# A change to a kernel

A Trainium2 kernel in Tile. Each change is traced through the code before it is run; then its result is given, and at the end why.

## The inputs

From the reference program:

~~~python
D_MODEL = 1024
BATCH = 1
SEQ = 256
DEPTH = 2
PLE_DIM = 256
D_FF = 2816
D_RNN = D_MODEL
RNN_BLOCKS = 16
RNN_BW = D_RNN // RNN_BLOCKS
CONV_W = 4
RG_C = 8.0
N_HEADS = 8
HEAD_DIM = 128
D_ATTN = N_HEADS * HEAD_DIM
Q_BLOCK = 128
N_IN = 2 * D_RNN + 3 * D_ATTN + N_HEADS + 2 * D_MODEL
EPS = 1e-6
GRID_W = 64
CTX_LEN = 256
CONV_WIDTH = 31
CONV_PAD = (CONV_WIDTH - 1) // 2
N_Q_HEADS = 16
N_KV_HEADS = 4
HEAD_DIM_2 = 64
WINDOW = 128
BLOCK = 128
ROPE_BASE = 10000.0
NORM_EPS = 1e-6
N_MOD = 9
N_CONV_LAYERS = (DEPTH + 1) // 2
N_ATTN_LAYERS = DEPTH // 2
Q_DIM = N_Q_HEADS * HEAD_DIM_2
KV_DIM = N_KV_HEADS * HEAD_DIM_2
_drawn_inputs = setup_inputs
def setup_inputs(seed=0):
    out = dict(first_inputs(seed))
    for name, value in second_inputs(seed + 1).items():
        if name != "x":
            out[name + "_2"] = value
    return out
def setup_inputs(seed=0):
    import zlib
    import numpy as np
    out = dict(_drawn_inputs(seed))
    spreads = {}
    factors = {'merge_b': 8.0,
     'rg_ba': 24.613,
     'rg_bx': 8.0,
     'q_norm': 5.802,
     'k_norm': 6.455,
     'ple_norm': 4.62,
     'ple_b_gate': 8.0,
     'conv_pw1_b_2': 8.0,
     'conv_dw_b_2': 5.441,
     'conv_ln_g_2': 2.688,
     'conv_ln_b_2': 7.131,
     'conv_pw2_b_2': 4.57,
     'attn_sink_2': 8.0}
    for name, (base, spread) in spreads.items():
        noise = np.random.default_rng([zlib.crc32(name.encode()), seed]).standard_normal(out[name].shape)
        drawn = base * np.exp(spread * noise) if base else spread * noise
        out[name] = __import__('jax').numpy.asarray(drawn.astype(out[name].dtype))
    for name, factor in factors.items():
        out[name] = (out[name] * factor).astype(out[name].dtype)
    return out
~~~

## The kernel

This version passes the check below. Parts that the changes do not touch are left out, as marked.

~~~python
import math
from contextlib import ExitStack, nullcontext
import numpy as np
import concourse.bass as bass
from concourse import mybir
from concourse._compat import with_exitstack
F32 = mybir.dt.float32
F32R = mybir.dt.float32r
BF16 = mybir.dt.bfloat16
AF = mybir.ActivationFunctionType
ALU = mybir.AluOpType
AX = mybir.AxisListType
PSUM = bass.MemoryType.PSUM
P = 128
D = 1024
KT = 8
S = 256
FF = 2816
FT = 22
EPS = 1e-6
NEG = -1.0e30
# ... lines 22 to 40 stand in the diff
NBIG = 13
ULEN = S + 2 * CPAD
_VSPEC = []
for _l in range(2):
    _VSPEC += [
        (f"ffn1_norm{_l}", 8), (f"mix_norm{_l}", 8), (f"merge_b{_l}", 16), (f"conv_w{_l}", 32),
        (f"conv_b{_l}", 8), (f"rg_ba{_l}", 8), (f"rg_bx{_l}", 8), (f"q_norm{_l}", 1),
        (f"k_norm{_l}", 1), (f"f_b{_l}", 1), (f"ffn2_norm{_l}", 8), (f"ple_norm{_l}", 8),
        (f"ple_b{_l}", 8),
    ]
_VSPEC += [("lam", 16), ("final_norm", 8), ("final_g", 8), ("c", 8), ("c_ctx", 8)]
_VSPEC += [(f"norm_g{_l}", 24) for _l in range(2)]
_VSPEC += [("pw1_b", 16), ("dw_w", 248), ("dw_b", 8), ("ln_g", 8), ("ln_b", 8), ("pw2_b", 8), ("sink", 16)]
# ... lines 54 to 60 left out
_CSPEC = [("ident", 128), ("tri", 128), ("triT", 128), ("sel", 32), ("oneh", 8), ("rot", 128), ("cos", 256), ("sin", 256)]
# ... lines 62 to 66 left out
def _constants():
# ... lines 68 to 82 left out
    inv = (10000.0 ** (-(np.arange(16, dtype=np.float32)) / np.float32(16))).astype(np.float32)
# ... lines 84 to 141 left out
        for nm, src_i, src_o in (("a", "ffn1_w_in", "ffn1_w_out"), ("b", "ffn2_w_in", "ffn2_w_out")):
            out[f"fi_{nm}{l}"] = _lay_ffin(a[src_i][l])
            out[f"fo_{nm}{l}"] = _lay_ffout(a[src_o][l])
        for nm, src_i, src_o in (("c", "ffn1_wi_2", "ffn1_wo_2"), ("d", "ffn2_wi_2", "ffn2_wo_2")):
# ... lines 146 to 155 left out
        for j, nm in enumerate(("rg_wa", "rg_wx")):
# ... lines 157 to 180 left out
def tile_body(ctx, tc, I, out, stop=None, dbg=None):
    nc = tc.nc
    V, A, G, T = nc.vector, nc.scalar, nc.gpsimd, nc.tensor
    cp = ctx.enter_context(tc.tile_pool(name="cp", bufs=1))
    wp = ctx.enter_context(tc.tile_pool(name="wp", bufs=WB))
    big = ctx.enter_context(tc.tile_pool(name="big", bufs=NBIG))
    tp = ctx.enter_context(tc.tile_pool(name="tp", bufs=2))
    sp = ctx.enter_context(tc.tile_pool(name="sp", bufs=8))
    pm = ctx.enter_context(tc.tile_pool(name="pm", bufs=4, space=PSUM))
    pst = ctx.enter_context(tc.tile_pool(name="pst", bufs=3, space=PSUM))
    pad = ctx.enter_context(tc.tile_pool(name="pad", bufs=1, space=PSUM))
    uid = [0]
    def nm(s):
        uid[0] += 1
        return f"{s}_{uid[0]}"
    X = cp.tile([P, KT, 2 * S], F32, tag="X", name="X")
    vec = cp.tile([P, NVS], F32, tag="vec", name="vec")
    ones = cp.tile([P, P], F32, tag="ones", name="ones")
    V.memset(ones, 1.0)
    nc.sync.dma_start(vec[:, 0:8], I["vec"][:, 0:8])
    raw0 = wp.tile([P, 2048], F32, tag="wraw", name="wraw0", bufs=2)
    for h in range(2):
        for k in range(4 * h, 4 * h + 4, 2):
            nc.sync.dma_start(X[:, k : k + 2, 0:S], I["x0"][:, k : k + 2, :])
        nc.sync.dma_start(raw0[:, h * 1024 : (h + 1) * 1024], I["fi_a0"][0, :, h * 1024 : (h + 1) * 1024])
    def vc(n, j=0, w=1):
# ... lines 207 to 212 stand in the diff
    tri = cp.tile([P, P], BF16, tag="trib", name="trib")
    triT = cp.tile([P, P], BF16, tag="triTb", name="triTb")
    oneh = cp.tile([40, 8], F32R, tag="onehr", name="onehr")
    def constants():
        nc.sync.dma_start(vec[:, 8:], I["vec"][:, 8:NVS])
        t = bigt([P, NC_])
        nc.sync.dma_start(t, I["cst"])
        c = lambda n: t[:, COFF[n][0] : COFF[n][0] + COFF[n][1]]
        V.tensor_copy(ident, c("ident"))
        V.tensor_copy(sel, c("sel"))
        V.tensor_copy(identb, c("ident"))
        V.tensor_copy(tri, c("tri"))
# ... lines 225 to 227 left out
    class Chunk:
        def __init__(self, src, E=2048, raw=None):
            if raw is None:
                raw = wp.tile([P, 2048], F32, tag="wraw", name=nm("wraw"), bufs=2)
                newest[0] = nc.sync.dma_start(raw[:, :E], src).ins
            self.p = []
            for o in range(0, E, 1024):
                e = min(1024, E - o)
                hi = wp.tile([P, 1024], F32R, tag="whi", name=nm("whi"))
                lo = wp.tile([P, 1024], F32R, tag="wlo", name=nm("wlo"))
                A.copy(hi[:, :e], raw[:, o : o + e])
                V.tensor_sub(lo[:, :e], raw[:, o : o + e], hi[:, :e])
                self.p.append((hi, lo))
# ... lines 241 to 244 left out
    load = Chunk
    def mm3(o, wh, wl, xh, xl, start, stop):
        T.matmul(o, wh, xh, start=start, stop=False)
        T.matmul(o, wh, xl, start=False, stop=False)
        newest[1] = T.matmul(o, wl, xh, start=False, stop=stop).ins
        return newest[1]
    def after(ins):
        return tc.issue_after(ins) if ins is not None else nullcontext()
    def ps(tag="mm"):
        pool = {"mm": pm, "st": pst, "ad": pad}[tag]
        return pool.tile([P, 512], F32, tag=tag, name=nm("ps" + tag))
    def tmp(w=S, tag=None, dt=F32, bufs=None):
        if tag is None:
            return tp.tile([P, w], dt, tag=f"t{w}", name=nm("tmp"), bufs=NT256 if w == S else NT512)
        return tp.tile([P, w], dt, tag=tag, name=nm("tmp"), bufs=bufs)
    def sm(w=2):
        return sp.tile([P, 8], F32, tag="sm", name=nm("sm"))[:, :w]
    def bigt(shape, dt=F32):
        n = 1
        for s_ in shape[1:]:
            n *= s_
        t = big.tile([P, 2048], dt, tag="big", name=nm("big"))[:, :n]
        if len(shape) == 3:
            t = t.rearrange("p (a b) -> p a b", a=shape[1])
        elif len(shape) == 4:
            t = t.rearrange("p (a b c) -> p a b c", a=shape[1], b=shape[2])
        return t
    class Sq:
        def __init__(self):
            self.n, self.last = 0, []
        def add(self, src):
            if self.n == 0:
                self.acc = tmp(S, "acc", bufs=4)
                G.tensor_tensor(out=self.acc, in0=src, in1=src, op=ALU.mult)
            elif self.n >= KT - 2:
                self.last.append(tmp())
                A.activation(self.last[-1], src, AF.Square)
            else:
                q = tmp()
                G.tensor_tensor(out=q, in0=src, in1=src, op=ALU.mult)
                G.tensor_tensor(out=self.acc, in0=self.acc, in1=q, op=ALU.add)
            self.n += 1
    def rs_cols(sq, inv, eps):
        p_ = ps("st")
        for i, q in enumerate([sq.acc] + sq.last):
# ... lines 290 to 300 stand in the diff
        for m in range(2):
            T.matmul(p_[:, m * P : (m + 1) * P], r[:, m : m + 1].to_broadcast([P, P]), ident, start=True, stop=True)
        R = tmp(S, "R")
        A.copy(R, p_[:, 0:S])
        return p_[:, 0:S], R
    def stt(o, a, s, b, op0, op1):
        V.scalar_tensor_tensor(o, a, s, b, op0, op1)
    def split(hi, lo, src):
        A.copy(hi, src)
        V.tensor_sub(lo, src, hi)
    class Pre:
        def __init__(self, gain):
            self.gain = gain
            self.h = None
        def add(self, n):
            if self.h is None:
                self.h = bigt([P, KT, S], F32R)
                self.l = bigt([P, KT, S], F32R)
                self.sq = Sq()
            x = X[:, n, 0:S]
            g = vc(self.gain, n)
            A.activation(self.h[:, n, :], x, AF.Copy, scale=g)
            stt(self.l[:, n, :], x, g, self.h[:, n, :], ALU.mult, ALU.subtract)
            self.sq.add(x)
        def done(self):
            self.r = rs_cols(self.sq, 1.0 / D, EPS)
            self.R = bcast(self.r)[1]
            self.Rb = self.R[:, None, :].to_broadcast([P, 2, S])
    def v2(ap):
        return ap.rearrange("p (a b) -> p a b", a=2)
# ... lines 331 to 336 left out
    def ffn1st(pre, fi, fo, after, hook, first=None):
# ... lines 338 to 350 left out
        for n in range(KT):
            b = ps()
            for r in range(2):
                W = load(I[fo][n, :, r * 11 * P : (r + 1) * 11 * P], 11 * P)
# ... lines 355 to 367 left out
        A.activation(t, ab, AF.Tanh, scale=1.0 / 32)
# ... lines 369 to 371 left out
        V.tensor_tensor(out=e, in0=e, in1=d, op=ALU.mult)
        for _ in range(4):
# ... lines 374 to 376 left out
        V.tensor_tensor(out=e, in0=e, in1=d, op=ALU.mult)
        atanh2(c2, e, t, d)
        V.tensor_scalar(d, lam, -1.0, 0.0, ALU.mult, ALU.max)
        V.tensor_tensor(out=c2, in0=c2, in1=d, op=ALU.add)
# ... lines 381 to 385 left out
        V.tensor_tensor(out=z, in0=w, in1=w, op=ALU.mult)
# ... lines 387 to 390 left out
    def mix(l, pre, after):
        pre.done()
        hh, hl, R, Rb, r = pre.h, pre.l, pre.R, pre.Rb, pre.r
        iv = sm()
        V.tensor_tensor(out=iv, in0=r, in1=r, op=ALU.mult)
# ... lines 396 to 405 left out
        pf = ps("st")
# ... lines 407 to 409 left out
        V.tensor_tensor(out=f1, in0=pf[:8, 0:S], in1=R[:8], op=ALU.mult)
        V.tensor_scalar(f1, f1, vec[:8, VOFF[f"f_b{l}"][0] : VOFF[f"f_b{l}"][0] + 1], None, ALU.add)
        stt(f2, f1, -1.0, f1, ALU.mult, ALU.max)
        A.activation(f2, f2, AF.Tanh, scale=0.5)
# ... lines 414 to 416 left out
        V.tensor_tensor(out=f2, in0=f2, in1=f3, op=ALU.mult)
        atanh2(f2, f2, f3, f4)
        V.tensor_scalar(f1, f1, 0.0, None, ALU.min)
        V.tensor_tensor(out=f2, in0=f2, in1=f1, op=ALU.subtract)
# ... lines 421 to 424 left out
        V.tensor_tensor(out=f3, in0=f1, in1=dc[0:8], op=ALU.subtract)
# ... lines 426 to 443 left out
            b = ps("st")
# ... lines 445 to 476 left out
        def qk(c, dst, gain):
# ... lines 478 to 490 left out
            pt = ps("st")
# ... lines 492 to 494 left out
            h0 = 2 * (c % 4)
# ... lines 496 to 515 left out
        def head(h):
            s = ps("st")
# ... lines 518 to 527 left out
            p_ = tmp(512)[:, 0 : 3 * P]
# ... lines 529 to 535 left out
            pt = ps("st")
# ... lines 537 to 556 left out
        def mgate(i, c):
# ... lines 558 to 560 left out
            for j in range(2):
                n = 2 * c + j
                A.activation(tg[i][:, n, :], t[:, j * S : (j + 1) * S], AF.Tanh, bias=hmb[:, i * 8 + n : i * 8 + n + 1], scale=0.5)
        for c in range(4):
            head(2 * c)
            mgate(0, c)
            lru_back(2 * c)
            head(2 * c + 1)
# ... lines 569 to 572 left out
        for c in range(4):
            b = gemm_pair(load(I[f"watt{l}"][c]), oh, ol)
            g = tg[1][:, 2 * c : 2 * c + 2, :].rearrange("p a b -> p (a b)")
            stt(g, g, 1.0, b, ALU.add, ALU.mult)
        mh = bigt([P, KT, S], F32R)
        ml = bigt([P, KT, S], F32R)
        for c in range(4):
            b = gemm_pair(load(I[f"wrnn{l}"][c]), yh, yl)
            g0 = tg[0][:, 2 * c : 2 * c + 2, :].rearrange("p a b -> p (a b)")
            g1 = tg[1][:, 2 * c : 2 * c + 2, :].rearrange("p a b -> p (a b)")
            stt(g0, g0, 1.0, b, ALU.add, ALU.mult)
            V.tensor_tensor(out=g0, in0=g0, in1=g1, op=ALU.add)
            split(mh[:, 2 * c : 2 * c + 2, :].rearrange("p a b -> p (a b)"), ml[:, 2 * c : 2 * c + 2, :].rearrange("p a b -> p (a b)"), g0)
        for c in range(4):
            b = gemm_pair(load(I[f"wo{l}"][c]), mh, ml)
            for j in range(2):
# ... lines 589 to 595 stand in the diff
        phl = bigt([P, 4, S], F32R)
        ph, pl = phl[:, 0:2, :], phl[:, 2:4, :]
        split(ph.rearrange("p a b -> p (a b)"), pl.rearrange("p a b -> p (a b)"), praw)
        hb = sp.tile([P, 8], F32, tag="hba", name=nm("hba"), bufs=1)
        V.tensor_scalar(hb, vc(f"ple_b{l}", 0, 8), 0.5, None, ALU.mult)
        W = load(I[f"pp{l}"])
        pj = bigt([P, KT, S])
        for c in range(4):
            q = ps()
            for j in range(2):
                for k in range(2):
                    mm3(q[:, j * S : (j + 1) * S], *W((2 * c + j) * 2 + k), ph[:, k, :], pl[:, k, :], k == 0, k == 1)
            A.copy(pj[:, 2 * c : 2 * c + 2, :].rearrange("p a b -> p (a b)"), q)
        for c in range(4):
            b = gemm_pair(load(I[f"pg{l}"][c]), pre.h, pre.l)
            t = tmp(512)
            V.tensor_tensor(out=v2(t), in0=v2(b), in1=pre.Rb, op=ALU.mult)
            for j in range(2):
                n = 2 * c + j
                tj = t[:, j * S : (j + 1) * S]
                A.activation(tj, tj, AF.Tanh, bias=hb[:, n : n + 1], scale=0.5)
                stt(tj, tj, 1.0, pj[:, n, :], ALU.add, ALU.mult)
# ... lines 618 to 624 stand in the diff
        p_ = ps("ad")
        for b in range(9):
            for h in range(2):
                raw = bigt([P, 2048])
                with after(newest[0]):
                    nc.sync.dma_start(raw, I[f"ada{l}"][9 * g + b, h])
                yield
                with after(newest[1]):
                    for q in range(4):
                        T.matmul(p_[32 * q : 32 * q + 32, :], cs[:, 4 * h + q, 16 - 2 * b : 48 - 2 * b], raw[:, q * 512 : (q + 1) * 512], start=b == 0 and h == 0, stop=b == 8 and h == 1, tile_position=(0, 32 * q))
        row = tmp(512)
        A.copy(row, p_)
        bias = tmp()[:, 0:36]
        o = VOFF[f"ada_b{l}"][0] + 36 * g
        nc.sync.dma_start(bias, I["vec"][:, o : o + 36])
        q = ps("st")
        for j in range(4):
            T.matmul(q[:, 32 * j : 32 * j + 32], row[:, j * P : (j + 1) * P], sel, start=True, stop=True)
            m = mods[:, l, 36 * g : 36 * g + 36, :].rearrange("p (b j) s -> p j b s", j=4)[:, j]
            ab = bias.rearrange("p (b j) -> p j b", j=4)[:, j, :, None].to_broadcast([P, 9, 2])
            V.tensor_tensor(out=m, in0=q[:, 32 * j : 32 * j + 18].rearrange("p (b s) -> p b s", s=2), in1=ab, op=ALU.add)
        yield
    todo = [ada(l, g) for l in range(2) for g in range(2)]
    def filler(n, keep=0):
        while n and len(todo) > keep:
            n -= 1
            if next(todo[0], 1):
                todo.pop(0)
                n += 1
    class Closing:
        def __init__(self):
            self.sq, self.gq = Sq(), Sq()
        def add(self, n):
            x = X[:, n, 0:S]
            self.sq.add(x)
            g = vc("final_norm", n)
            if n == 0:
                self.ga = tmp(S, "acc", bufs=4)
                A.activation(self.ga, x, AF.Square, scale=g)
            else:
                q = tmp()
                A.activation(q, x, AF.Square, scale=g)
                V.tensor_tensor(out=self.ga, in0=self.ga, in1=q, op=ALU.add)
        def cols(self):
            r1 = rs_cols(self.sq, 1.0 / D, EPS)
            p_ = ps("st")
# ... lines 671 to 679 left out
    def col(s):
        return slice(s * S, (s + 1) * S)
    def prepare(l):
        for i in range(3):
            sc = mods[:, l, 24 * i + 8 : 24 * i + 16, :]
            stt(sc, sc, 1.0, vc(f"norm_g{l}", 8 * i, 8)[:, :, None].to_broadcast([P, 8, 2]), ALU.add, ALU.mult)
            if i != 1:
                gt = mods[:, l, 24 * i + 16 : 24 * i + 24, :]
                V.tensor_scalar(gt, gt, 0.5, None, ALU.mult)
    def mod(l, i, what, n, s):
        j = 24 * i + 8 * what + n
        return mods[:, l, j, s : s + 1]
    class Act:
        def __init__(self, nt=KT, streams=(0, 1)):
            w = S * len(streams)
            self.o, self.per = streams[0] * S, 2048 // w
            self.hs, self.ls = [[bigt([P, self.per, w], F32R) for _ in range(-(-nt // self.per))] for _ in range(2)]
        def h(self, n, c):
            return self.hs[n // self.per][:, n % self.per, c.start - self.o : c.stop - self.o]
        def l(self, n, c):
            return self.ls[n // self.per][:, n % self.per, c.start - self.o : c.stop - self.o]
    def modnorm(l, i, s, r, H, gain=None):
        Rs = bcast(r)
        for n in range(KT):
            t = tmp()
            g = mod(l, i, 1, n, s) if gain is None else gain[:, n : n + 1]
            stt(t, X[:, n, col(s)], g, Rs[n >= RPS], ALU.mult, ALU.mult)
            A.activation(H.h(n, col(s)), t, AF.Identity, bias=mod(l, i, 0, n, s))
            stt(H.l(n, col(s)), t, mod(l, i, 0, n, s), H.h(n, col(s)), ALU.add, ALU.subtract)
    class After:
        def __init__(self):
            self.sq = [Sq(), Sq()]
        def add(self, n, s):
            self.sq[s].add(X[:, n, col(s)])
        def r(self, s):
            return rs_cols(self.sq[s], 1.0 / D, EPS)
    BOTH = slice(0, 2 * S)
    def pair_s(Ws, H, s, tag="mm"):
        bs = [ps(tag) for _ in Ws]
        js = [(i, j) for i in range(len(Ws)) for j in range(2)]
        order = [(k, q) for k in range(KT) for q in js] if len(Ws) > 1 else [(k, q) for q in js for k in range(KT)]
# ... lines 721 to 731 stand in the diff
    class Feed:
        def __init__(self, l, i, fi, fo):
            self.l, self.i, self.fi, self.fo = l, i, I[fi], I[fo]
        def ins(self, a, f0, f1, H, streams, hook=no_hook, f=None):
            both = len(streams) == 2
            f = f0 if f is None else f
            def use(f, c, g, u):
                t = tmp(512)[:, : c.stop - c.start] if both else tmp()
                A.activation(t, g, AF.Silu)
                V.tensor_tensor(out=t, in0=t, in1=u, op=ALU.mult)
                split(a.h(f - f0, c), a.l(f - f0, c), t)
            while f < f1:
                m = 2 if f == 0 and f1 > 1 else 1
                if m == 2 or not both:
                    Ws = [load(self.fi[f + q]) for q in range(m)]
                    for s in streams[::-1]:
                        for q, b in enumerate(pair_s(Ws, H, s)):
                            use(f + q, col(s), b[:, 0:S], b[:, S:512])
                else:
                    use(f, BOTH, *pair_j(load(self.fi[f]), H))
                f += m
                hook("in", f)
        def outs(self, a, f0, f1, streams, after=None, hook=no_hook, tail=None):
            both = len(streams) == 2
            nf = f1 - f0
            cuts = [(0, nf)] if nf <= 16 else [(0, 11), (11, nf)]
            n = 0
            while n < KT:
                m = 2 if n == 6 and after and both else 1
                Ws = [[load(self.fo[n + e, :, (f0 + p) * P : (f0 + q) * P], (q - p) * P) for p, q in cuts] for e in range(m)]
                for c in [BOTH] if both and m == 1 else [col(s) for s in streams[::-1]]:
                    for e in range(m):
                        b = ps()
                        for j in range(nf):
                            W, o = (Ws[e][0], 0) if j < cuts[0][1] else (Ws[e][1], cuts[1][0])
                            mm3(b[:, 0 : c.stop - c.start], *W(j - o), a.h(j, c), a.l(j, c), j == 0, j == nf - 1)
                        for s in streams[::-1]:
                            if c.start <= s * S < c.stop:
                                x = X[:, n + e, col(s)]
                                stt(x, b[:, s * S - c.start : s * S - c.start + S], mod(self.l, self.i, 2, n + e, s), x, ALU.mult, ALU.add)
                                if after:
                                    after.add(n + e, s)
                    if m == 2 and tail and c.start:
                        tail()
                n += m
                hook("out", n)
        def run(self, H, after, streams, hook=no_hook, tail=None):
            cut = (0, 11, FT) if len(streams) == 2 else (0, FT)
            for f0, f1 in zip(cut, cut[1:]):
                a = Act(f1 - f0, streams)
# ... lines 782 to 870 stand in the diff
        nc.sync.dma_start(aux[:, 0:640], I["cst"][:, COFF["rot"][0] :])
        rot, cos, sin = aux[:, 0:P], aux[:, P : P + S], aux[:, P + S : 640]
        kT = aux[:, 640:1664].rearrange("p (a b) -> p a b", a=2)
        half = (slice(0, 64), slice(64, P))
        vt = bigt([P, 4, 256])
        Wv, Wk = load(I["av"][0]), load(I["ak"][0])
        def keys_values(h):
            b = ps()
            for m in range(2):
                tb = slice((2 * h + m) * P, (2 * h + m + 1) * P)
                for k in range(KT):
                    mm3(b[:, m * S : (m + 1) * S], H.h(k, tb), H.l(k, tb), *Wv(k, S), k == 0, k == KT - 1)
            A.copy(vt[:, 2 * h : 2 * h + 2, :].rearrange("p a b -> p (a b)"), b)
            return pair_s([Wk], H, h)[0]
        b = keys_values(1)
        for t in range(2):
            A.copy(kT[:, t, P : 3 * P], b[:, t * S : (t + 1) * S])
        def rope(dst, src, scale):
            t, u = tmp(512), tmp(512)
            A.activation(t, src, AF.Copy, scale=scale)
            pr = ps("st")
            T.matmul(pr, rot, t, start=True, stop=True)
            G.tensor_tensor(out=v2(t), in0=v2(t), in1=cos[:, None, :].to_broadcast([P, 2, S]), op=ALU.mult)
            V.tensor_tensor(out=v2(u), in0=v2(pr), in1=sin[:, None, :].to_broadcast([P, 2, S]), op=ALU.mult)
# ... lines 895 to 944 left out
                pt = ps("st")
# ... lines 946 to 967 left out
        for h in range(N):
# ... lines 969 to 971 left out
            if h % 2 == 0:
                pp = bigt([P, 2, 2, 512])
            turn(pr, pp[:, h % 2])
            if h + 2 < N:
                next(g[h + 2])
# ... lines 977 to 979 left out
        for c in range(4):
            b = pair_s([load(I["ao"][c])], o, 0)[0]
            for j in range(2):
                n = 2 * c + j
                x = X[:, n, xs]
                stt(x, b[:, j * S : (j + 1) * S], mod(l, 1, 2, n, 0), x, ALU.mult, ALU.add)
                after.add(n, 0)
    def dump(s=0):
        for n in range(KT):
            nc.sync.dma_start(out[:, n, :], X[:, n, col(s)])
    warm = pst.tile([P, 512], F32, tag="st", name="warm")
    A.activation(sm(1), ones[:, 0:1], AF.Silu)
    for _ in range(WARM):
        T.matmul(warm[:, 0:P], ones, ones, start=True, stop=True)
    pre = Pre("ffn1_norm0")
    for n in range(KT):
        pre.add(n)
    first = Chunk(None, raw=raw0)
    constants()
    V.memset(cs, 0.0)
# ... lines 1000 to 1025 stand in the diff
            c = After()
# ... lines 1027 to 1046 stand in the diff
        mix(l, p1, p2)
# ... lines 1048 to 1054 stand in the diff
        if l == 0:
# ... lines 1056 to 1076 stand in the diff
    modnorm(0, 0, 0, r12, H, gain=gg)
    R = bcast(r1)[1]
    for n in range(KT):
        x = X[:, n, col(0)]
# ... lines 1081 to 1148 stand in the diff
        return dump()
    H = Act(KT, (0,))
    modnorm(1, 2, 0, nxt.r(0), H)
    nxt = After()
    Feed(1, 2, "fi_d1", "fo_d1").run(H, nxt, (0,))
    R = bcast(nxt.r(0))[0]
    for n in range(KT):
        x = X[:, n, col(0)]
        stt(x, x, vc("final_g", n), R, ALU.mult, ALU.mult)
        if n % 2:
            nc.sync.dma_start(out[:, n - 1 : n + 1, :], X[:, n - 1 : n + 1, col(0)])
_OUT = (P, KT, S)
def kernel(**inputs):
    import concourse.bacc as _bacc
# ... lines 1163 to 1169 stand in the diff
        tile_body(tc, I, out)
    r = _run(nc, [arrays], core_ids=[0])
    o = r.results[0]["out"]
    return np.ascontiguousarray(o.transpose(2, 1, 0).reshape(1, S, D))
~~~

## The check

Each version is built for the chip and then run in the instruction-level simulator with its race detector on. The run must end, and the outputs must be finite and agree with the reference within bounds. A version can fail by a data race, a semaphore race, a deadlock, NaN or inf, wrong values, a read of memory that it has not written, or a refusal by the build. The simulator fills memory that was never written with NaN and refuses most reads of bytes that still belong to an earlier tile. Tile gives a tile its slot at its first write; tiles of one tag take their slots in the order in which the code first writes them, while other ready work may be reordered; a deadlock over slots is found when the kernel is built.

## Change 1, to the kernel above

~~~diff
--- before.py
+++ after.py
@@ -22,19 +22,10 @@
 RG_C = 8.0
 CONVW = 31
 CPAD = 15
-NPE = 12
-BG_IN = 2.2
-BG_OUT = 2.6
-BG_PLE = 3.0
-BG_X = 18.0
-ADA_X = 0
-ADA_J = 4
 WARM = 14
-BG_0 = 8.0
 RPS = 2
-ADA_F = 3
-AHEAD = 8
-LATE = (7, 8)
+TAPS_PE = {5: 15, 6: 31, 7: 31}
+CONV_ORDER = "h0 h1 a h6 a h2 a p6 a h3 a h7 h4 a h5 p5 p7"
 NT256 = 6
 NT512 = 4
 WB = 5
@@ -207,6 +198,8 @@
         return vec[:, VOFF[n][0] + j : VOFF[n][0] + j + w]
     mhalf = cp.tile([P, 8], F32, tag="mhalf", name="mhalf")
     V.memset(mhalf, -0.5)
+    onesd = cp.tile([P, P], F32, tag="onesd", name="onesd")
+    V.memset(onesd, 1.0 / D)
     ident = cp.tile([P, P], F32, tag="ident", name="ident")
     sel = cp.tile([P, 32], F32, tag="sel", name="sel")
     identb = cp.tile([P, P], BF16, tag="identb", name="identb")
@@ -290,11 +283,11 @@
             for m in range(2):
                 T.matmul(p_[:, m : m + 1], q[:, m * P : (m + 1) * P], ones[:, 0:1], start=i == 0 and m == 0, stop=i == 2 and m == 1)
         return rs_psum(p_, inv, eps)
-    def rs_psum(p_, inv, eps):
-        v = sm()
-        V.tensor_scalar(v, p_[:, 0:2], inv, eps, ALU.mult, ALU.add)
-        r = sm()
-        G.tensor_tensor(out=r, in0=v, in1=mhalf[:, 0:2], op=ALU.pow)
+    def rs_psum(p_, inv, eps, w=2):
+        v = sm(w)
+        V.tensor_scalar(v, p_[:, 0:w], inv, eps, ALU.mult, ALU.add)
+        r = sm(w)
+        G.tensor_tensor(out=r, in0=v, in1=mhalf[:, 0:w], op=ALU.pow)
         return r
     def bcast(r):
         p_ = ps("st")
@@ -589,7 +582,7 @@
                 x = X[:, 2 * c + j, 0:S]
                 stt(x, b[:, j * S : (j + 1) * S], 0.5, x, ALU.mult, ALU.add)
                 after.add(2 * c + j)
-    def ple(l, pre, after, hook):
+    def ple(l, pre, after):
         pre.done()
         praw = tmp(512)
         nc.sync.dma_start(praw, I[f"pT{l}"])
@@ -618,7 +611,6 @@
                 x = X[:, n, 0:S]
                 stt(x, tj, 0.5, x, ALU.mult, ALU.add)
                 after.add(n)
-            hook("ple", c)
     mods = cp.tile([P, 2, 72, 2], F32, tag="mods", name="mods")
     cs = cp.tile([P, KT, 48], F32, tag="cs", name="cs")
     def ada(l, g):
@@ -721,11 +713,11 @@
         for k, (i, j) in order:
             mm3(bs[i][:, j * S : (j + 1) * S], *Ws[i](j * KT + k), H.h(k, col(s)), H.l(k, col(s)), k == 0 and j == 0, k == KT - 1 and j == 1)
         return bs
-    def pair_j(W, H):
+    def pair_j(W, H, by_k=False):
         bs = [ps(), ps()]
-        for j, b in enumerate(bs):
-            for k in range(KT):
-                mm3(b, *W(j * KT + k), H.h(k, BOTH), H.l(k, BOTH), k == 0, k == KT - 1)
+        order = [(j, k) for j in range(2) for k in range(KT)]
+        for j, k in sorted(order, key=lambda q: q[1]) if by_k else order:
+            mm3(bs[j], *W(j * KT + k), H.h(k, BOTH), H.l(k, BOTH), k == 0, k == KT - 1)
         return bs
     def no_hook(*_):
         pass
@@ -782,89 +774,115 @@
                 self.ins(a, f0, f1, H, streams, hook)
                 self.outs(a, f0, f1, streams, after if f1 == FT else None, hook, tail)
     class Conformer:
-        def __init__(self, l, s, npe):
-            self.l, self.s, self.npe = l, s, npe
-            self.C = bigt([P, KT, S])
-        def front(self, H):
-            s, npe = self.s, self.npe
-            self.acc = tmp(S, "acc", bufs=4)
-            U = {}
-            Uhl = bigt([P, 3, 2, ULEN], F32R) if npe else None
-            self.marks = marks = {}
-            def head(n):
-                with after(marks.get(n - 2)):
-                    b = pair_s([load(I["pw1"][n])], H, s)[0]
-                t = tmp()
-                A.activation(t, b[:, S:512], AF.Sigmoid, bias=vc("pw1_b", 8 + n))
-                u = U[n] = tp.tile([P, ULEN], F32, tag="U", name=nm("U"), bufs=2)
-                G.memset(u[:, 0:CPAD], 0.0)
-                G.memset(u[:, CPAD + S : ULEN], 0.0)
-                stt(u[:, CPAD : CPAD + S], b[:, 0:S], vc("pw1_b", n), t, ALU.add, ALU.mult)
-                if not npe:
-                    return
-                Us = Uhl[:, n % 3]
+        def __init__(self, l):
+            self.l = l
+            self.Cs = [bigt([P, 4, 2 * S]) for _ in range(2)]
+            self.U, self.Us, self.ready = {}, {}, set()
+        def C(self, n):
+            return self.Cs[n // 4][:, n % 4, :]
+        def pointwise(self, n, H):
+            b = pair_j(load(I["pw1"][n]), H)
+            t = tmp(512)
+            A.activation(t, b[1], AF.Sigmoid, bias=vc("pw1_b", 8 + n))
+            u = self.U[n] = tp.tile([P, 2, ULEN], F32, tag="U", name=nm("U"), bufs=3)
+            G.memset(u[:, :, 0:CPAD], 0.0)
+            G.memset(u[:, :, CPAD + S : ULEN], 0.0)
+            stt(u[:, :, CPAD : CPAD + S], v2(b[0]), vc("pw1_b", n), v2(t), ALU.add, ALU.mult)
+            if n not in TAPS_PE:
+                self.ready.add(n)
+            else:
+                Us = self.Us[n] = bigt([P, 2, 2, ULEN], F32R)
                 split(Us[:, 0], Us[:, 1], u)
-                whl = sp.tile([P, 2, npe], F32, tag="whl", name=nm("whl"), bufs=2)
-                dw = vc("dw_w", n * CONVW, npe)
-                A.copy(whl[:, 0].bitcast(F32R), dw)
-                V.tensor_tensor(out=whl[:, 1], in0=dw, in1=whl[:, 0], op=ALU.subtract)
-                pc = ps("st")
-                for j in range(npe):
-                    dg = tp.tile([P, 2, P], F32R, tag="t256", name=nm("dg"), bufs=NT256)
-                    A.activation(dg[:, 0, :], ident, AF.Copy, scale=whl[:, 0, j : j + 1])
-                    G.tensor_scalar(dg[:, 1, :], ident, whl[:, 1, j : j + 1], None, ALU.mult)
-                    marks[n] = mm3(pc[:, 0:S], dg[:, 0, :], dg[:, 1, :], Us[:, 0, j : j + S], Us[:, 1, j : j + S], j == 0, j == npe - 1)
-                A.activation(self.C[:, n, :], pc[:, 0:S], AF.Identity, bias=vc("dw_b", n))
-            head(0)
-            yield 2.8
+        def taps_pe(self, n):
+            npe, Us = TAPS_PE[n], self.Us.pop(n)
+            whl = sp.tile([P, 2, CONVW], F32, tag="whl", name=nm("whl"), bufs=2)[:, :, :npe]
+            dw = vc("dw_w", n * CONVW, npe)
+            A.copy(whl[:, 0].bitcast(F32R), dw)
+            V.tensor_tensor(out=whl[:, 1], in0=dw, in1=whl[:, 0], op=ALU.subtract)
+            pc = ps("st")
+            for j in range(npe):
+                dg = tp.tile([P, 2, P], F32R, tag="t256", name=nm("dg"), bufs=NT256)
+                A.activation(dg[:, 0, :], ident, AF.Copy, scale=whl[:, 0, j : j + 1])
+                G.tensor_scalar(dg[:, 1, :], ident, whl[:, 1, j : j + 1], None, ALU.mult)
+                mm3(v2(pc), dg[:, 0, :], dg[:, 1, :], Us[:, 0, :, j : j + S], Us[:, 1, :, j : j + S], j == 0, j == npe - 1)
+                yield
+            A.activation(self.C(n), pc, AF.Identity, bias=vc("dw_b", n))
+            self.ready.add(n)
+        def taps(self):
             for n in range(KT):
-                if n + 1 < KT:
-                    head(n + 1)
-                    yield 2.8
-                c, u = self.C[:, n, :], U.pop(n)
+                npe = TAPS_PE.get(n, 0)
+                while n not in self.ready:
+                    yield None
+                c, u = v2(self.C(n)), self.U.pop(n)
                 w = lambda j: vc("dw_w", n * CONVW + j)
                 if not npe:
-                    V.tensor_scalar(c, u[:, 0:S], w(0), vc("dw_b", n), ALU.mult, ALU.add)
+                    V.tensor_scalar(c, u[:, :, 0:S], w(0), vc("dw_b", n), ALU.mult, ALU.add)
                 for j in range(npe or 1, CONVW):
-                    stt(c, u[:, j : j + S], w(j), c, ALU.mult, ALU.add)
-                    yield 0.4
-                if n == 0:
-                    G.tensor_copy(self.acc, c)
-                elif n < KT - 1:
-                    G.tensor_tensor(out=self.acc, in0=self.acc, in1=c, op=ALU.add)
+                    stt(c, u[:, :, j : j + S], w(j), c, ALU.mult, ALU.add)
+                    yield 0.75
+        def front(self, H):
+            taps, credit = self.taps(), 0.0
+            def run(us):
+                nonlocal credit
+                credit += us
+                while credit > 0:
+                    c = next(taps, None)
+                    if c is None:
+                        return
+                    credit -= c
+            for w in CONV_ORDER.split():
+                if w[0] == "h":
+                    self.pointwise(int(w[1]), H)
+                    run(7.5 if int(w[1]) else 0.0)
+                elif w[0] == "p":
+                    for _ in self.taps_pe(int(w[1])):
+                        run(0.68)
+                else:
+                    filler(3)
+                    run(3.6)
+            run(1e9)
+            assert not self.U
         def norm(self):
-            s, C = self.s, self.C
+            C = self.C
             p_ = ps("st")
-            T.matmul(p_[:, 0:S], ones, self.acc, start=True, stop=False)
-            self.marks[KT] = T.matmul(p_[:, 0:S], ones, C[:, KT - 1, :], start=False, stop=True).ins
-            mu = tmp()
-            A.activation(mu, p_[:, 0:S], AF.Copy, scale=1.0 / D)
+            for n in range(KT):
+                self.mark = T.matmul(p_, onesd, C(n), start=n == 0, stop=n == KT - 1).ins
             pv = ps("st")
             for n in range(KT):
-                c = C[:, n, :]
-                V.tensor_tensor(out=c, in0=c, in1=mu, op=ALU.subtract)
-                q = tmp()
-                A.activation(q, c, AF.Square)
-                for m in range(2):
-                    T.matmul(pv[:, m : m + 1], q[:, m * P : (m + 1) * P], ones[:, 0:1], start=n == 0 and m == 0, stop=n == KT - 1 and m == 1)
-            R = bcast(rs_psum(pv, 1.0 / D, EPS))[1]
-            self.Z = Act(KT, (s,))
+                V.tensor_tensor(out=C(n), in0=C(n), in1=p_, op=ALU.subtract)
+                q = tmp(512)
+                A.activation(q, C(n), AF.Square)
+                for m in range(4):
+                    T.matmul(pv[:, m : m + 1], q[:, m * P : (m + 1) * P], ones[:, 0:1], start=n == 0 and m == 0, stop=n == KT - 1 and m == 3)
+            r = rs_psum(pv, 1.0 / D, EPS, 4)
+            R = ps("st")
+            for m in range(4):
+                T.matmul(R[:, m * P : (m + 1) * P], r[:, m : m + 1].to_broadcast([P, P]), ident, start=True, stop=True)
+            self.Z = Act()
             for n in range(KT):
-                c = C[:, n, :]
+                c = C(n)
                 stt(c, c, vc("ln_g", n), R, ALU.mult, ALU.mult)
                 A.activation(c, c, AF.Silu, bias=vc("ln_b", n))
-                split(self.Z.h(n, col(s)), self.Z.l(n, col(s)), c)
-        def back(self, after, parts=((0, 1), (2,), (3,))):
-            l, s = self.l, self.s
-            for cs_ in parts:
-                for c, b in zip(cs_, pair_s([load(I["pw2"][c]) for c in cs_], self.Z, s)):
-                    for j in range(2):
-                        n = 2 * c + j
-                        t = tmp()
-                        A.activation(t, b[:, j * S : (j + 1) * S], AF.Identity, scale=mod(l, 1, 2, n, s), bias=bg2[:, n, s : s + 1])
-                        x = X[:, n, col(s)]
-                        V.tensor_tensor(out=x, in0=x, in1=t, op=ALU.add)
-                        after.add(n, s)
+                split(self.Z.h(n, BOTH), self.Z.l(n, BOTH), c)
+        def back(self, after, tail):
+            l = self.l
+            def use(n, s, b):
+                t = tmp()
+                A.activation(t, b, AF.Identity, scale=mod(l, 1, 2, n, s), bias=bg2[:, n, s : s + 1])
+                x = X[:, n, col(s)]
+                V.tensor_tensor(out=x, in0=x, in1=t, op=ALU.add)
+                after.add(n, s)
+            for c in range(3):
+                for j, b in enumerate(pair_j(load(I["pw2"][c]), self.Z, c == 0)):
+                    for s in (1, 0):
+                        use(2 * c + j, s, b[:, s * S : (s + 1) * S])
+            W = load(I["pw2"][3])
+            for s in (1, 0):
+                b = pair_s([W], self.Z, s)[0]
+                for j in range(2):
+                    use(6 + j, s, b[:, j * S : (j + 1) * S])
+                if s:
+                    tail()
     def attend(l, H, after):
         xs = col(0)
         aux = big.tile([P, 2048], F32, tag="big", name=nm("big"))
@@ -1000,26 +1018,10 @@
     for j, n in enumerate(("c", "c_ctx")):
         A.activation(cs[:, :, 16 + j], vc(n, 0, 8), AF.Silu)
     c2, m2 = softplus_table()
-    class Background:
-        def __init__(self):
-            self.q, self.credit = [], 0.0
-        def run(self, us):
-            self.credit += us
-            while self.q and self.credit > 0:
-                c = next(self.q[0], None)
-                if c is None:
-                    self.q.pop(0)
-                else:
-                    self.credit -= c
-            if not self.q:
-                self.credit = 0.0
-    back = Background()
-    SLACK = {"in": BG_IN, "out": BG_OUT, "ple": BG_PLE}
     def hook_ada(kind, i):
         if i % 3 < 2 if kind == "in" else i % 2:
             filler(1, keep=2)
-    def hook_b0(kind, i):
-        hook_ada(kind, i)
+    def hook_b1(kind, i):
         if (kind, i) == ("in", 3):
             nc.sync.dma_start(X[:, :, S : 2 * S], I["ctx0"])
         if (kind, i) == ("in", 7):
@@ -1027,20 +1029,11 @@
             for n in range(KT):
                 c.add(n, 1)
             V.tensor_copy(rctx, c.r(1))
-    def hook_bg(kind, i):
-        back.run(SLACK[kind])
-    def hook_x(kind, i):
-        back.run(SLACK[kind])
-        if kind == "out" and i > KT - ADA_X:
-            filler(1)
-    def ctx_norm(cv):
-        cv.norm()
-        yield 10.0
     rctx = sp.tile([P, 2], F32, tag="rctx", name="rctx", bufs=1)
     bg2 = cp.tile([P, 8, 2], F32, tag="bg2", name="bg2")
     for l in range(2):
         p1 = Pre(f"mix_norm{l}")
-        ffn1st(pre, f"fi_a{l}", f"fo_a{l}", p1, hook_bg if l else hook_ada, None if l else first)
+        ffn1st(pre, f"fi_a{l}", f"fo_a{l}", p1, no_hook if l else hook_ada, None if l else first)
         if stop == f"ffn1_{l}":
             return dump()
         p2 = Pre(f"ffn2_norm{l}")
@@ -1048,7 +1041,7 @@
         if stop == f"mix_{l}":
             return dump()
         p3 = Pre(f"ple_norm{l}")
-        ffn1st(p2, f"fi_b{l}", f"fo_b{l}", p3, hook_bg if l else hook_b0)
+        ffn1st(p2, f"fi_b{l}", f"fo_b{l}", p3, hook_b1 if l else hook_ada)
         if stop == f"ffn2_{l}":
             return dump()
         pre = Closing() if l else Pre("ffn1_norm1")
@@ -1056,21 +1049,12 @@
             filler(99, keep=2)
             prepare(0)
             V.tensor_tensor(out=bg2, in0=mods[:, 0, 40:48, :], in1=vc("pw2_b", 0, 8)[:, :, None].to_broadcast([P, 8, 2]), op=ALU.mult)
-            H = Act(KT, (1,))
+        else:
+            H = Act()
             modnorm(0, 0, 1, rctx, H)
-        ple(l, p3, pre, hook_bg)
+        ple(l, p3, pre)
         if stop == f"ple_{l}":
             return dump()
-        if l == 0:
-            cur = After()
-            Feed(0, 0, "fi_c0", "fo_c0").run(H, cur, (1,))
-            if stop == "b2ffn1c_0":
-                return dump(1)
-            H = Act(KT, (1,))
-            modnorm(0, 1, 1, cur.r(1), H)
-            cc_ = Conformer(0, 1, 0)
-            back.q += [cc_.front(H), ctx_norm(cc_)]
-    H = Act(KT, (0,))
     r1, r12 = pre.cols()
     gg = sp.tile([P, 8], F32, tag="gg", name="gg", bufs=1)
     V.tensor_tensor(out=gg, in0=vc("final_norm", 0, 8), in1=mods[:, 0, 8:16, 0], op=ALU.mult)
@@ -1081,68 +1065,46 @@
         stt(x, x, vc("final_norm", n), R, ALU.mult, ALU.mult)
     if stop == "first":
         return dump()
-    back.run(1e9)
+    H2 = []
+    def tail_of(l, i, cur):
+        def tail():
+            H2.append(Act())
+            modnorm(l, i, 1, cur.r(1), H2[-1])
+        return tail
+    def then(l, i, cur):
+        H = H2.pop()
+        modnorm(l, i, 0, cur.r(0), H)
+        return H
+    cur = After()
+    Feed(0, 0, "fi_c0", "fo_c0").run(H, cur, (0, 1), tail=tail_of(0, 1, cur))
+    if stop in ("b2ffn1_0", "b2ffn1c_0"):
+        return dump("c" in stop)
+    H = then(0, 1, cur)
+    cv = Conformer(0)
+    cv.front(H)
+    cv.norm()
+    with after(cv.mark):
+        filler(12)
     nxt = After()
-    cc_.back(nxt, ((0, 1),))
-    cur = After()
-    Feed(0, 0, "fi_c0", "fo_c0").run(H, cur, (0,), hook_x)
-    if stop == "b2ffn1_0":
-        return dump()
-    H = Act(KT, (0,))
-    modnorm(0, 1, 0, cur.r(0), H)
-    cx = Conformer(0, 0, NPE)
-    back.q.append(cx.front(H))
-    back.run(BG_0)
-    cc_.back(nxt, ((2,), (3,)))
-    Hc = Act(KT, (1,))
-    V.tensor_copy(rctx, nxt.r(1))
-    modnorm(0, 2, 1, rctx, Hc)
-    ff = Feed(0, 2, "fi_d0", "fo_d0")
-    a = Act(AHEAD)
-    left = 38 - ADA_J - ADA_X
-    for f in range(AHEAD):
-        late = f - (AHEAD - len(LATE))
-        if late < 0:
-            for _ in range(ADA_F):
-                if left > 0:
-                    filler(1)
-                    left -= 1
-                back.run(BG_X / ADA_F)
-        elif late == 0:
-            back.run(1e9)
-            cx.norm()
-        with after(cx.marks[LATE[late]] if late >= 0 else None):
-            ff.ins(a, 0, f + 1, Hc, (1,), f=f)
-    filler(left)
-    cx.back(nxt)
+    cv.back(nxt, tail_of(0, 2, nxt))
     if stop in ("b2mid_0", "b2midc_0"):
         return dump("c" in stop)
-    H = Act()
-    modnorm(0, 2, 0, nxt.r(0), H)
-    modnorm(0, 2, 1, rctx, H)
-    nxt = After()
-    ff.ins(a, 0, AHEAD, H, (0,))
-    hook = lambda *_: filler(1)
-    ff.outs(a, 0, AHEAD, (0, 1), None, hook)
-    a = Act(FT - AHEAD)
-    ff.ins(a, AHEAD, FT, H, (0, 1), hook)
-    filler(99)
-    prepare(1)
-    H = Act()
-    ff.outs(a, AHEAD, FT, (0, 1), nxt, hook, lambda: modnorm(1, 0, 1, nxt.r(1), H))
+    H = then(0, 2, nxt)
+    cur = After()
+    prep = []
+    def hook_j(kind, i):
+        filler(1)
+        if not todo and not prep:
+            prep.append(prepare(1))
+    Feed(0, 2, "fi_d0", "fo_d0").run(H, cur, (0, 1), hook_j, tail_of(1, 0, cur))
     if stop in ("b2ffn2_0", "b2ffn2c_0"):
         return dump("c" in stop)
-    modnorm(1, 0, 0, nxt.r(0), H)
+    H = then(1, 0, cur)
     cur = After()
-    H2 = []
-    def tail():
-        H2.append(Act())
-        modnorm(1, 1, 1, cur.r(1), H2[0])
-    Feed(1, 0, "fi_c1", "fo_c1").run(H, cur, (0, 1), tail=tail)
+    Feed(1, 0, "fi_c1", "fo_c1").run(H, cur, (0, 1), tail=tail_of(1, 1, cur))
     if stop in ("b2ffn1_1", "b2ffn1c_1"):
         return dump("c" in stop)
-    H = H2[0]
-    modnorm(1, 1, 0, cur.r(0), H)
+    H = then(1, 1, cur)
     nxt = After()
     attend(1, H, nxt)
     if stop == "b2mid_1":
@@ -1163,7 +1125,7 @@
     import concourse.tile as _tile
     from concourse.bass_utils import run_bass_kernel_spmd as _run
     arrays = layout(inputs)
-    nc = _bacc.Bacc("TRN2", target_bir_lowering=False, num_devices=1)
+    nc = _bacc.Bacc("TRN2", target_bir_lowering=False, num_devices=1, dynamic_dma_scratch_size=1024)
     I = {n: nc.dram_tensor(n, a.shape, mybir.dt.from_np(a.dtype), kind="ExternalInput").ap() for n, a in arrays.items()}
     out = nc.dram_tensor("out", _OUT, F32, kind="ExternalOutput").ap()
     with _tile.TileContext(nc, schedule_with_timeline_sim=True) as tc:
~~~

### Trace

1. The diff in order.
- Constants: the `BG_*`, `ADA_*`, `NPE`, `AHEAD` and `LATE` knobs go; `TAPS_PE` and `CONV_ORDER` come.
- `onesd` is a new F32 `cp` tile [128,128].
- `rs_psum` takes a width `w`.
- `ple` loses its hook.
- `pair_j` gains `by_k`.
- `Conformer` now holds both streams at once: `Cs` is two `big` tiles, `U` is [P,2,286] with 3 slots, `Us` is one `big` tile per PE channel, and `norm` works on 512 columns.
- `Background` and its hooks go; the context load and `rctx` move to `hook_b1` in layer 1.
- The tail sequence becomes uniform `Feed.run` calls with `tail_of` and `then`.
- `dynamic_dma_scratch_size=1024` is passed to Bacc.

2. New names. `V.memset(onesd, 1.0 / D)` precedes every matmul that uses it, and 1/1024 is exact in fp32. `mhalf` has 8 columns and `sm(w)` slices 8, so w=4 fits. `hook_bg` and `hook_x` have no printed user left: `ffn1st` receives `no_hook`, `hook_ada` or `hook_b1`. In `back` the parameter `after` shadows the helper, and only `after.add` is called there; at the top level `with after(cv.mark)` still reaches the helper.

3. Who writes the context columns and `rctx` before `modnorm(0, 0, 1, rctx, H)`? In layer 1, `hook_b1` loads `X[:, :, S:2S]` at ("in",3) and copies `c.r(1)` into `rctx` at ("in",7). Both lie inside `ffn1st(p2, ...)`, which is called before the `else` branch. The gain comes from `prepare(0)`, run in layer 0 after `filler(99, keep=2)`. Stream 0 of `H` is filled later by `modnorm(0, 0, 0, r12, H, gain=gg)`, before `Feed(0, 0)` reads `BOTH`. Every half has its writer.

4. The three `U` slots: does a fourth `pointwise` write before an earlier channel's taps are issued? First writes go 0,1,6,2,3,7,4,5. Channel 0 has 30 yields of 0.75.
- h1 gives 7.5: 10 steps. The following `a` gives 3.6: 5 steps, credit -0.15.
- h6 gives 10 more (25); `a` gives 5 more (30). Channel 0 is fully issued just before h2 takes a slot.
- h2 and `a` carry channel 1 to 15. p6 has 31 trips of 0.68, about 28 steps: channel 1 finishes and channel 2 reaches 13.
- `a` brings it to 18, and h3 then takes a slot freed by 0, 1 or 6.
- h3 and `a` finish channel 2 and bring 3 to 3. h7 finds slot 2 free; h4 reuses one whose readers are issued; h5 can reuse 7's slot, because with 31 PE taps `U[7]` is read only by `split`.
No first write precedes the readers it must wait for.

5. The end of the tap generator. Channel 5 takes PE taps 0 to 14; then VectorE takes j=15..30, 16 steps, onto `C(5)`, which already holds the bias. Channel 6 pops `U[6]` and yields nothing. Channel 7 gives `yield None` until `ready`, and `run` returns on None. After p7 completes, `ready.add(7)` has run, `run(1e9)` ends the generator, and all eight names have been popped, so the assert holds. Each channel gets 31 taps and one bias.

6. Shapes in `taps_pe`. `v2(pc)` is [P,2,256], 512 fp32, exactly one bank. `Us[:, 0, :, j:j+S]` reaches column 30+255=285, the last of 286. `split` fills all 286, with borders from the two memsets and the centre 15..270 from `stt`. `whl` is sliced to npe columns and both of its rows are written. Nothing unwritten is read.

7. PSUM in `norm`. `p_`, `pv` and `R` are three `st` tiles, and `pst` has 3. Could the third wait on the first for ever? `p_` is last read at the subtraction of channel 7, which needs neither `pv`'s result nor `R`. `pv` starts only at n=0, m=0. The Trainium skill's page on PSUM says that `first_mm` clears the bits of the bank and that a matmul without it overwrites where the bit is clear; columns 1 to 3 therefore begin by overwriting, and then accumulate over n. Each VectorE instruction here has at most one PSUM tensor input: `p_` in the subtraction, `pv` in the `tensor_scalar`, `R` in the `stt`. GpSimd's `pow` reads SBUF `v`. The arithmetic is mean, centred square sum times 1/D plus EPS, power -0.5, for four 128-token blocks; the broadcast matmuls return blocks 0..3 to their columns.

8. `pair_j` with `by_k`. The sort alternates j between two separate `pm` tiles, with start at k==0 in each. Two groups are open at once but in different banks, so neither clears the other's bits. A load gives two `whi`/`wlo` pairs out of five, and both stay available.

9. The 13 `big` slots. In the conformer: `H` 4, `Cs` 2, `Us` at most 2 with pending readers (7 and 5; 6 is consumed at p6), leaving five for ada `raw`. In `back`, `Z` 4 and the tail's `H2` 4. In a `Feed`, `H` 4 and `a` 6 leave 3 for `raw`; the second half's `a` is written after the first half's `outs`. At the tail, `a` 6 and the new Act 4 fit. In `ple(1)`: `p3` 2, `H` 4, `phl` and `pj`, total 8.

10. Square tiles held in `t256` and `acc`. In `back`, channels 6 and 7 run s=1 first, then `tail` consumes them through `cur.r(1)`, then s=0. Only two `last` tiles are pending out of six slots, and two of four `acc`.

11. The ada counts. Each generator yields 19 times, so two remain worth 38. `CONV_ORDER` holds six `a`, 18 calls, and `filler(12)` makes 30. `hook_j` takes 8, and the ninth hook empties `todo` and calls `prepare(1)`; the first half alone has ten "in" hooks. `prep` then holds one None and is non-empty, so there is no second scaling. `mods` of layer 1 is thus complete before `tail_of(1, 0, cur)`. `with after(cv.mark)` puts the filler's PE work behind an earlier matmul, so it makes no cycle.

12. Space. `U` grows from 2×1144 to 3×2288 bytes, +4576; `onesd` adds 512 and `whl` some 304 before padding. The total cannot be formed, but the scratch size falls to 1024. The Trainium skill's page on SBUF gives 16 KiB of scratch per partition for the SWDGE descriptor ring; if that was the default here, about 15 KiB is freed, more than the growth. All printed DMAs are `nc.sync`, which the skill classes as HWDGE, with no SBUF ring.

13. Weighing. The riskiest new access is the fourth write to tag `U`; it is closed by the credit run, in which channel 0's thirtieth tap is issued before h2. The reduced scratch is the residual build risk, with no printed GpSimd DMA to need it. No step leads to a fault, so the forecast is that the check will be passed.

Verdict before the run: it passes the check (chance of passing: 84 in 100).

### Result

The version passed the check. It also gave the right result on a Trainium2 chip.

## Why change 1 passed

A near version read memory that it had not written, or went out of bounds:

~~~text
RuntimeError: Attempt to read data for sbuf tensor big_2718_19299 (id: 2352) accessed memory that's potentially conflicting with
  - big_2740_19456 (line 259, id: 2369)
~~~

From that version to this one (the hunks that bear on the fault; one other is left out):

~~~diff
--- before.py
+++ after.py
@@ -26,5 +26,5 @@
 RPS = 2
 TAPS_PE = {5: 15, 6: 31, 7: 31}
-CONV_ORDER = "h0 h1 a h6 a h2 a p6 a h3 a h7 h4 a h5 p7 p5"
+CONV_ORDER = "h0 h1 a h6 a h2 a p6 a h3 a h7 h4 a h5 p5 p7"
 NT256 = 6
 NT512 = 4
@@ -778,5 +778,5 @@
             self.l = l
             self.Cs = [bigt([P, 4, 2 * S]) for _ in range(2)]
-            self.U, self.Us = {}, {}
+            self.U, self.Us, self.ready = {}, {}, set()
         def C(self, n):
             return self.Cs[n // 4][:, n % 4, :]
@@ -789,5 +789,7 @@
             G.memset(u[:, :, CPAD + S : ULEN], 0.0)
             stt(u[:, :, CPAD : CPAD + S], v2(b[0]), vc("pw1_b", n), v2(t), ALU.add, ALU.mult)
-            if n in TAPS_PE:
+            if n not in TAPS_PE:
+                self.ready.add(n)
+            else:
                 Us = self.Us[n] = bigt([P, 2, 2, ULEN], F32R)
                 split(Us[:, 0], Us[:, 1], u)
@@ -806,7 +808,10 @@
                 yield
             A.activation(self.C(n), pc, AF.Identity, bias=vc("dw_b", n))
+            self.ready.add(n)
         def taps(self):
             for n in range(KT):
                 npe = TAPS_PE.get(n, 0)
+                while n not in self.ready:
+                    yield None
                 c, u = v2(self.C(n)), self.U.pop(n)
                 w = lambda j: vc("dw_w", n * CONVW + j)
@@ -817,17 +822,25 @@
                     yield 0.75
         def front(self, H):
-            back = Background()
-            back.q.append(self.taps())
+            taps, credit = self.taps(), 0.0
+            def run(us):
+                nonlocal credit
+                credit += us
+                while credit > 0:
+                    c = next(taps, None)
+                    if c is None:
+                        return
+                    credit -= c
             for w in CONV_ORDER.split():
                 if w[0] == "h":
                     self.pointwise(int(w[1]), H)
-                    back.run(7.5 if int(w[1]) else 0.0)
+                    run(7.5 if int(w[1]) else 0.0)
                 elif w[0] == "p":
                     for _ in self.taps_pe(int(w[1])):
-                        back.run(0.68)
+                        run(0.68)
                 else:
                     filler(3)
-                    back.run(3.6)
-            back.run(1e9)
+                    run(3.6)
+            run(1e9)
+            assert not self.U
         def norm(self):
             C = self.C
~~~

The weakest place is channel 5, which is split between engines: `taps_pe` writes `C(5)` with 15 taps plus the bias, then VectorE adds taps 15 to 30 through `stt(c, ..., c, ...)`, which reads `C(5)`. For accesses to the same bytes Tile follows the order of the written code, so the write in `taps_pe`, the `A.activation` out of `pc`, must come first there.

Counting `run`, after h5 channel 4 has 7 of its 30 steps. In the near version p7 came next: 29 steps, 23 for channel 4 and 6 on `C(5)` before p5 wrote it. Now p5 is first; its 14 steps bring channel 4 only to 21. `while n not in self.ready: yield None` enforces the same order whatever the credits, and `run` returns on None where `Background` would have dropped the generator.

The message fits. Counting names from `Cs[1]` as big_2718, two `pointwise` calls take nine each, then the fresh `ada` takes one PSUM tile and three raws: the third is big_2740. Without the five PSUM tiles that is 17, as ids 2352 and 2369 differ. So, likely, `Cs[1]` received the slot of that raw at its later first write, and the bytes of `C(5)` still belonged to it. The deciding rule, no read of bytes of an earlier tile, is the checker's; the order comes from the code.

The trace in hindsight. The forecast was right. Step 5 came nearest the risk: "onto C(5), which already holds the bias" is true, but it counted no steps to show that p5 precedes the first VectorE tap, and it used `ready` only for channel 7. Step 13 chose tag `U` as the riskiest access; its count holds, yet the near version failed at `C(5)`. Step 3 rested partly on the left-out hook calls of `ffn1st`, and step 12 on a guessed default scratch size. The build settles step 12's space doubt; the matching outputs settle that the context reached `rctx`.

To carry over. When one engine starts an accumulator and a credit-driven generator continues it on another, count the credits to see that the starting write is issued before the first continuing read, or find the gate that enforces it.
